# A change to a kernel

A Trainium2 kernel in raw Bass. Each change is traced through the code before it is run; then its result is given, and at the end why.

## The inputs

From the reference program:

~~~python
D_MODEL = 1024
BATCH = 1
SEQ = 512
DEPTH = 2
GRID_W = 64
CTX_LEN = 256
EPS = 1e-6
N_MIXERS = 3
POOL_SLOT, ATTN_SLOT, SGU_SLOT = 0, 1, 2
N_POOL_LAYERS = len(range(POOL_SLOT, DEPTH, N_MIXERS))
N_ATTN_LAYERS = len(range(ATTN_SLOT, DEPTH, N_MIXERS))
N_SGU_LAYERS = len(range(SGU_SLOT, DEPTH, N_MIXERS))
CTX_LAST_READER = max([i for i in range(DEPTH) if i % N_MIXERS == ATTN_SLOT], default=-1)
POOL_WINDOWS = (2, 4, 8, 16)
POOL_GROUPS = len(POOL_WINDOWS)
POOL_CH = D_MODEL // POOL_GROUPS
HEAD_DIM = 64
N_Q_HEADS = D_MODEL // HEAD_DIM
N_KV_HEADS = 4
Q_PER_KV = N_Q_HEADS // N_KV_HEADS
Q_DIM = N_Q_HEADS * HEAD_DIM
KV_DIM = N_KV_HEADS * HEAD_DIM
QKV_DIM = Q_DIM + 2 * KV_DIM
ROPE_THETA = 10000.0
ROPE_AXIS_DIM = HEAD_DIM // 2
Q_BLOCK = 128
CHUNK = 128
SGU_WIDTH = D_MODEL
SGU_CH = 128
SGU_GROUPS = SGU_WIDTH // SGU_CH
N_EXPERT_GROUPS = 4
EXPERTS_PER_GROUP = 4
N_EXPERTS = N_EXPERT_GROUPS * EXPERTS_PER_GROUP
TOPK_IN_GROUP = 2
D_EXPERT = 256
def setup_inputs(seed=0):
    out = dict(first_inputs(seed))
    for name, value in second_inputs(seed + 1).items():
        if name != "x":
            out[name + "_2"] = value
    return out
def setup_inputs(seed=0):
    import zlib
    import numpy as np
    out = dict(_drawn_inputs(seed))
    spreads = {}
    factors = {'norm1_g': 4.539,
     'pool_ls': 3.415,
     'attn_qg': 8.0,
     'attn_kg': 8.0,
     'moe_brg': 20.754,
     'moe_bre': 37.401,
     'norm2_g': 6.733,
     'pool_b': 3.188,
     'ffn_conv_b_2': 20.933,
     'norm_gains_2': 4.614}
    for name, (base, spread) in spreads.items():
        noise = np.random.default_rng([zlib.crc32(name.encode()), seed]).standard_normal(out[name].shape)
        drawn = base * np.exp(spread * noise) if base else spread * noise
        out[name] = __import__('jax').numpy.asarray(drawn.astype(out[name].dtype))
    for name, factor in factors.items():
        out[name] = (out[name] * factor).astype(out[name].dtype)
    return out
~~~

## The kernel

This version passes the check below. Parts that the changes do not touch are left out, as marked.

~~~python
import numpy as np
# ... lines 2 to 7 stand in the diff
ALU = mybir.AluOpType
ACT = mybir.ActivationFunctionType
AX = mybir.AxisListType
NB0, NB1 = 27, 23
EPS = 1e-6
NEG = -1e30
CELL = 2048
CELLS = 9
VEC = {}
CST = {}
def _lay(table, names):
    at = 0
    for name, n in names:
        table[name] = (at, n)
        at += n
    return at
NVEC = _lay(VEC, [("cc", 16), ("bmod", 96), ("n1g", 16), ("n2g", 16), ("poolb", 8), ("poolls", 8),
                  ("qg", 1), ("kg", 1), ("ng", 64), ("convw", 264), ("convb", 88), ("wr", 320), ("br", 2)])
# ... lines 26 to 29 left out
def build(nc, A):
    def phase(n):
        PHASES.append((n,int(nc.get_next_instruction_name().split('-')[1])))
    class Mark:
        def __init__(self, sem, key, val):
            self.sem, self.key, self.val = sem, key, val
    class Engine:
        def __init__(self, eng, name):
            self.eng, self.name, self.sem, self.n, self.seen = eng, name, nc.alloc_semaphore("s_" + name), 0, {}
        def w(self, *marks):
            for m in marks:
                if m is not None and self.seen.get(m.key, 0) < m.val:
                    self.eng.wait_ge(m.sem, m.val)
                    self.seen[m.key] = m.val
            return self
        def d(self, ins):
            ins.then_inc(self.sem, 1)
            self.n += 1
            return Mark(self.sem, self.name, self.n)
        def last(self):
            return Mark(self.sem, self.name, self.n)
    class Dma:
        def __init__(self, name):
            self.sem, self.name, self.n = nc.alloc_semaphore("d_" + name), "d_" + name, 0
        def d(self, ins):
            ins.then_inc(self.sem, 16)
            self.n += 16
            return Mark(self.sem, self.name, self.n)
# ... lines 58 to 60 left out
    pe, dve, act, pool = (Engine(nc.tensor, "pe"), Engine(nc.vector, "dve"), Engine(nc.scalar, "act"),
                          Engine(nc.gpsimd, "pool"))
    sp = Engine(nc.sync, "sp")
    T, V, S, G, Y = nc.tensor, nc.vector, nc.scalar, nc.gpsimd, nc.sync
    def join(*extra):
# ... lines 66 to 86 stand in the diff
    def VC(name, i=0, n=None):
        a, m = VEC[name]
        return vec[:, a + i:a + i + (m - i if n is None else n)]
    def W(off, *shape):
        n = 1
        for s in shape:
            n *= s
        assert off + n <= NW, (off, shape)
        v = work[:, off:off + n]
        names = "abcd"[:len(shape)]
        if len(shape) > 1:
            v = v.rearrange("p (%s) -> p %s" % (" ".join(names), " ".join(names)),
                            **{c: s for c, s in zip(names[1:], shape[1:])})
        return v
    def view(base, off, *shape):
        n = 1
        for s in shape:
            n *= s
        v = base[:, off:off + n]
        names = "abcd"[:len(shape)]
        if len(shape) > 1:
            v = v.rearrange("p (%s) -> p %s" % (" ".join(names), " ".join(names)),
# ... lines 109 to 114 stand in the diff
    class Unit:
        def __init__(self, src, n, reg=None):
            k = -(-n // CELL)
# ... lines 118 to 126 stand in the diff
                cell_free[i] = None
            self.ap = ring[:, self.c * CELL:self.c * CELL + n]
            self.m = cell_sem[self.c].next()
            sp_list.append((waits, self.ap, src, cell_sem[self.c].sem, reg))
        def v(self, *shape):
            return view(ring, self.c * CELL, *shape)
# ... lines 133 to 139 stand in the diff
    m_v = d_v.d(S.dma_start(vec[:, :], A["vec"]))
    m_c = d_c.d(S.dma_start(cst[:, :], A["cst"]))
    m_sc = dve.d(V.memset(sc[:, :, :], 0.0))
    m_sc = act.w(m_v, m_sc).d(S.activation(sc[:, :, 0:2], VC("cc").rearrange("p (k s) -> p k s", s=2), ACT.Silu))
    for e in (pe, dve, act, pool):
        e.w(m_c, m_v)
    xm, hm = [[[] for _ in range(8)] for _ in range(2)], [[] for _ in range(8)]
    def load_x():
        for X, src, q, s in ((XL, "xT", d_x, 0), (XC, "ctxT", d_xc, 1)):
            m = q.next()
            sp_list.append(([], X[:, :, :], A[src].rearrange("(c p) n -> p c n", p=128), q.sem, None))
            for c in range(8):
                xm[s][c] = [m]
    ident = C("ident")
    identb = sb("identb", 128, BF16)
    negm = sb("negm", 512, BF16)
# ... lines 156 to 160 left out
    def adaln_step(layer, n, b):
# ... lines 162 to 174 left out
        cols = PS[:, b, 128:256].rearrange("p (j s) -> p j s", s=32)[:, :, 0:2]
        bias = VC("bmod", layer * 48 + 4 * n, 4).unsqueeze(2).to_broadcast([128, 4, 2])
        bank[b] = [dve.w(m).d(V.tensor_tensor(mod[:, layer, 4 * n:4 * n + 4, :], cols, bias, ALU.add))]
# ... lines 178 to 191 left out
    sq_use, rs_use, sq_n = [None] * 4, [None, None], [0]
    def rstd(src, n, s, ready):
        phase('rstd')
        G = n // 128
# ... lines 196 to 209 left out
        bank[s] = [m]
# ... lines 211 to 219 left out
    def modulated(layer, k, out, streams, rs_=None):
        if rs_ is None:
            rs_ = {s: stats(s) for s in streams}
        marks = {}
        dve.w(pe.last(), act.last(), dve.last())
        for s in streams:
# ... lines 226 to 228 left out
            for c in range(8):
                o = out(c, s)
                m1 = dve.w(m).d(V.scalar_tensor_tensor(
# ... lines 232 to 238 left out
    HL = HB[:, 0:4096].rearrange("p (c n) -> p c n", n=512)
    def pool_mixer(rs_, filler):
        phase('pool_mixer')
        PH = HB[:, :].rearrange("p (c n) -> p c n", n=800)
        pads = [PH[:, :, 0:8], PH[:, :, 520:536], PH[:, :, 792:800]]
        for a in pads:
            mz = dve.d(V.memset(a, 0.0))
# ... lines 246 to 251 left out
        for g in range(4):
            h = 1 << g
            src = PH[:, 2 * g:2 * g + 2, :]
# ... lines 255 to 258 left out
            for st in range(g + 1):
                d = 1 << st
                dst = (Sa, Sb)[st % 2]
                m = dve.w(m).d(V.tensor_tensor(dst[:, :, 0:n - d], src[:, :, 0:n - d], src[:, :, d:n], ALU.add))
                n -= d
                src = dst
            dve.w(m)
            for s, (a, o, L) in enumerate(((8, 0, 512), (536, 512, 256))):
# ... lines 267 to 270 left out
                for at, t, k in ((0, 0, h), (8, L - h + 1, h - 1)):
# ... lines 272 to 274 left out
                    m1 = dve.d(V.tensor_tensor(tmp, src[:, :, a - h + t:a - h + t + k],
# ... lines 276 to 279 left out
            for mo in range(2):
                c = 2 * g + mo
                for s, (o, L, X) in enumerate(((0, 512, XL), (512, 256, XC))):
                    b = 2 + (2 * c + s) % 4
                    pe.w(*bank[b])
                    for k in range(2):
                        i = mm(PS[:, b, 0:L], w[:, g, k, mo * 128:(mo + 1) * 128], PT[:, 2 * g + k, o:o + L],
                               k == 0, k == 1)
                    mp = pe.d(i)
                    y = W(9600 + (s * 2 + c % 2) * 512, L)
                    ma = act.w(mp, prev).d(S.activation(y, PS[:, b, 0:L], ACT.Identity,
                                                        scale=plv[:, 0, c, s:s + 1], bias=plv[:, 1, c, s:s + 1]))
# ... lines 292 to 296 left out
        u.free(pe.last())
    XS, YS = A["xs"], A["ys"]
    d_xs0 = Dma("xs0")
    d_sc = [Dma(f"sc{i}") for i in range(12)]
# ... lines 301 to 309 stand in the diff
        m = dve.w(*after).d(V.memset(z, 0.0))
        act.w(m)
        zero_mark.append(d_xs0.d(S.dma_start(XS.rearrange("(b p) n -> p b n", p=128),
                                             z.unsqueeze(1).to_broadcast([128, NB0, 1024]))))
    def moe(layer, nt, NB, filler):
        phase('moe')
        streams = (0, 1) if nt == 6 else (0,)
        H = HT if nt == 6 else HL
        mh = modulated(layer, 1, lambda c, s: H[:, c, 0:512] if s == 0 else H[:, c, 512:768], streams)
        htok = W(0, 6, 1024)
        mt = []
        lt = W(6144, 768)
        segs = ((0, 512, 4), (512, 256, 5))[:len(streams)]
        wr = VC("wr", layer * 160, 160).rearrange("p (k e) -> p k e", e=20)
# ... lines 324 to 347 left out
        at = [6912]
# ... lines 349 to 357 left out
        L = new(nt, 20)
        chain = [dve.w(m_l).d(V.tensor_copy(L, PS[:, 6, 0:nt * 20].rearrange("p (t e) -> p t e", e=20)))]
        bank[6] = [chain[0]]
# ... lines 361 to 383 left out
        step(V.scalar_tensor_tensor(out=e2, in0=O1, scalar=-3e38, in1=ein, op0=ALU.mult, op1=ALU.add))
# ... lines 385 to 420 left out
        bank[4] = bank[5] = [chain[0]]
# ... lines 422 to 454 left out
        def load(b):
            q = d_xs[b % 3]
            m = q.next()
            sp_list.append(([*sc_marks, xs_use.get(b - 3)], xs[b % 3], XS[b * 128:(b + 1) * 128, :], q.sem, None))
# ... lines 459 to 489 left out
        def down(b):
# ... lines 491 to 499 left out
            ms = []
            for hf in range(2):
# ... lines 502 to 506 left out
                dst = yb[b % 2][:, hf * 512:(hf + 1) * 512]
                if hf:
                    mk = dve.w(m, y_use.get(b - 2)).d(V.tensor_copy(dst, PS[:, k, :]))
                else:
                    mk = act.w(m, y_use.get(b - 2)).d(S.activation(dst, PS[:, k, :], ACT.Copy))
# ... lines 512 to 536 left out
        use = [None, None]
        tm = []
        for t in range(nt):
            gm = []
            pool.w(use[t % 2])
            for i in range(2):
                n = 2 * (t % 2) + i
                gm.append(d_ga[n].d(G.indirect_dma_start(
                    gb[n], None, YS[:, :], bass.IndirectOffsetOnAxis(slot[:, i, t:t + 1].bitcast(U32), 0))))
            n = 2 * (t % 2)
            m = dve.w(gm[0]).d(V.tensor_scalar(ytok[:, t, :], gb[n], gate[:, 0, t:t + 1], None, ALU.mult))
            use[t % 2] = dve.w(gm[1], m).d(V.scalar_tensor_tensor(
                out=ytok[:, t, :], in0=gb[n + 1], scalar=gate[:, 1, t:t + 1], in1=ytok[:, t, :],
                op0=ALU.mult, op1=ALU.add))
            tm.append(use[t % 2])
        for c in range(8):
            for s in streams:
                X, ts_ = ((XL, range(4)), (XC, range(4, 6)))[s]
                b = (c % 2) * 2 + s
                pe.w(*bank[b], *[tm[t] for t in ts_])
                for i, t in enumerate(ts_):
                    q = T.transpose(PS[:, b, i * 128:(i + 1) * 128], ytok[:, t, c * 128:(c + 1) * 128], ident)
                m = pe.d(q)
                n = len(ts_) * 128
                bank[b] = [dve.w(m).d(V.scalar_tensor_tensor(
                    out=X[:, c, :], in0=PS[:, b, 0:n], scalar=mod[:, layer, 40 + c, s:s + 1], in1=X[:, c, :],
# ... lines 563 to 569 stand in the diff
        st = W(o + 1536 + 3072, 2, 2, 3)
        p_use, t_use, pm, tmk = [None, None], {}, {}, {}
        rot = [0]
        def chain(u, h):
            p, t = units_[u]
            m = scores(p, t, h)
            s3 = PS[:, 2 * h:2 * h + 2, :].rearrange("p a n -> p (a n)")[:, 0:768]
            x = st[:, u % 2, h, :]
            P = Pb[h]
            if bias is not None:
                b1, b2 = bias(p, t, h)
# ... lines 581 to 585 left out
            m2 = act.w(m1, p_use[h]).d(S.activation(P, s3, ACT.Exp, bias=x[:, 0:1], accum_out=x[:, 1:2]))
# ... lines 587 to 590 left out
        def turn(u, h):
            mk = []
            for i in range(2):
# ... lines 594 to 600 left out
                dst = Tb[u % 2][h][:, 3 * i:3 * i + 3, :].rearrange("p a n -> p (a n)")
                if i == 0:
                    k = act.w(m, t_use.get(u - 2)).d(S.activation(dst, PS[:, b, 0:384], ACT.Copy))
                else:
                    k = dve.w(m, t_use.get(u - 2)).d(V.tensor_copy(dst, PS[:, b, 0:384]))
                bank[b] = [k]
                mk.append(k)
            p_use[h] = m
            tmk[(u, h)] = mk
        def pv(u):
            p, t = units_[u]
            if t == 0:
                pe.w(*bank[6])
            pe.w(*tmk[(u, 0)], *tmk[(u, 1)])
            for n in range(6):
                for h in range(2):
                    i = mm(PS[64 * h:64 * h + 64, 6, t * 128:(t + 1) * 128], values(p, t, n, h), Tb[u % 2][h][:, n, :],
# ... lines 618 to 630 stand in the diff
                chain(u + 1, 1)
            pv(u)
    d_rope = Dma("rope")
    def attention():
        phase('attention')
        mh = modulated(1, 0, lambda c, s: HT[:, c, 0:512] if s == 0 else HT[:, c, 512:768], (0, 1))
        Q = W(0, 8, 512)
        K = W(4096, 4, 768)
        Vt = W(7168, 6, 256)
        rope = W(8704, 2, 512)
        m_rope = d_rope.d(S.dma_start(rope, A["rope"]))
        o = 9728
        sq = [W(o + i * 512, 512) for i in range(2)]
        rr = [W(o + 1024 + i * 512, 512) for i in range(2)]
        kn = [W(o + 2048 + i * 512, 512) for i in range(2)]
        t1 = [W(o + 3072 + i * 512, 512) for i in range(2)]
        qs = W(o + 4096, 1)
        mz = dve.d(V.memset(K, 0.0))
        mq = dve.d(V.tensor_scalar(qs, VC("qg"), 0.125, None, ALU.mult))
        count = [0]
        hold = {}
        def head_norm(m, b, n, g, with_rope, outs):
# ... lines 653 to 657 left out
            m2 = pe.d(mm(PS[:, 2 + i, 0:n], C("blk"), sq[i][:, 0:n], True, True))
# ... lines 659 to 684 left out
        for c in range(2):
            for s, (a, n) in enumerate(((0, 512), (512, 256))):
# ... lines 687 to 692 left out
                mk = head_norm(m, s, n, VC("kg"), s == 0, [(K[pr, h, a:a + n], pr) for pr, h in halves])
# ... lines 694 to 702 left out
        for n in range(2):
# ... lines 704 to 706 left out
            for j in range(4):
# ... lines 708 to 712 left out
                mk = head_norm(m, b, 512, qs, True, [(Q[:, 4 * n + j, :], slice(0, 128))])
            u.free(m)
        join()
        OT = HL
        def scores(p, t, h):
            kv = 2 * (p // 4) + h
            pe.w(*bank[2 * h], *bank[2 * h + 1])
            q = Q[:, p, t * 128:(t + 1) * 128]
            mm(PS[:, 2 * h, :], q, K[:, kv, 0:512], True, True)
            return pe.d(mm(PS[:, 2 * h + 1, 0:256], q, K[:, kv, 512:768], True, True))
        def values(p, t, n, h):
# ... lines 724 to 730 stand in the diff
            u = Unit(A["wo"][n], 4096)
            w = u.v(8, 512)
            pe.w(u.m)
            for j in range(4):
                c, b = 4 * n + j, j % 2
                pe.w(*bank[b])
                for k in range(8):
                    i = mm(PS[:, b, :], w[:, k, j * 128:(j + 1) * 128], OT[:, k, :], k == 0, k == 7)
                m = pe.d(i)
                bank[b] = [dve.w(m).d(V.scalar_tensor_tensor(
                    out=XL[:, c, :], in0=PS[:, b, :], scalar=mod[:, 1, 16 + c, 0:1], in1=XL[:, c, :],
# ... lines 742 to 761 stand in the diff
        R, m = rstd(lambda c: HL[:, c, :], 512, 0, hm)
        for c in range(8):
            t = sq[:, c % 2, :]
            dve.w(m, an_use[c % 2], sq_use[c % 2])
            m1 = dve.d(V.scalar_tensor_tensor(
                out=t, in0=HL[:, c, :], scalar=VC("ng", (i * 4 + n) * 8 + c, 1), in1=R,
                op0=ALU.mult, op1=ALU.mult))
            y = t
            if permuted:
                y = y.rearrange("p (r l) -> p l r", r=4)
                x = XL[:, c, :].rearrange("p (l r) -> p l r", r=4)
            else:
                x = XL[:, c, :]
# ... lines 775 to 801 stand in the diff
        for i in range(2):
            for h in range(2):
# ... lines 804 to 847 stand in the diff
            i2 = j % 2
            q, k = q2[i2], k2[i2][h]
            pe.w(*qk_m[j], *bank[b0], *bank[b0 + 1], *bank[b0 + 2])
            for n in range(4):
                s = slice(n * 128, n * 128 + 128)
# ... lines 853 to 856 left out
            qk_use[j] = m
            z = PS[:, b0:b0 + 3, :].rearrange("p a n -> p (a n)")[:, 0:1280]
            t, s_ = Tz[h], Sp[h]
            m1 = act.w(m, tz_use.get(h)).d(S.activation(t, z, ACT.Abs))
            m1 = act.w(m1).d(S.activation(t, t, ACT.Exp, scale=-1.0))
            m1 = act.w(m1).d(S.activation(t, t, ACT.Ln, bias=1.0))
            m2 = dve.w(m1, sp_use.get(h)).d(V.scalar_tensor_tensor(out=s_, in0=z, scalar=0.0, in1=t, op0=ALU.max,
# ... lines 864 to 868 left out
        def sums(j, h):
# ... lines 870 to 883 left out
            sp_use[h] = m
# ... lines 885 to 889 left out
            a_m[h] = (m1,)
        def pv(j):
            pe.w(mV, *a_m[0], *a_m[1], *bank[7])
            o = [PS[64 * h:64 * h + 64, 7, :] for h in range(2)]
            def v(n, h):
                return Vt[:, n, (2 * j + h) * 64:(2 * j + h) * 64 + 64]
            for n in range(4):
                for h in range(2):
                    mm(o[h][:, n * 128:n * 128 + 128], v(n, h), Tz[h][:, n * 128:n * 128 + 128], n == 0, False)
            for n, a, c, L in ((0, 512, 128, 384), (1, 1024, 256, 256), (2, 896, 384, 128)):
                for h in range(2):
# ... lines 901 to 907 stand in the diff
            head(j, 1)
            if j + 1 < 8:
                qk(j + 1)
# ... lines 911 to 923 stand in the diff
        m1 = d_tab.d(S.dma_start(oh[0:33, :], A["onehot"]))
        m2 = d_tab.d(S.dma_start(rel[0:33, :], A["rel"]))
        pe.w(m2)
        b = 0
        at = 0
        ms = []
        for g, n in ((0, 1792), (1, 256), (2, 256)):
            for c in range(0, n, 512):
                L = min(512, n - c)
                pe.w(*bank[b])
                m = pe.d(mm(PS[0:8, b, 0:L], rel[0:33, g * 8:g * 8 + 8], oh[0:33, at:at + L], True, True))
                ms.append(act.w(m).d(S.activation(tb[0:8, g, c:c + L], PS[0:8, b, 0:L], ACT.Copy)))
                bank[b] = [ms[-1]]
                at += L
                b += 1
        TAB = A["tab"]
        act.w(ms[-1])
        at = 0
        for g, n in ((0, 1792), (1, 256), (2, 256)):
            m_tab = d_tab.d(S.dma_start(TAB[:, at:at + n], tb[0:8, g, 0:n]))
            at += n
        join(m_tab)
        Vt = W(0, 3, 4, 512)
# ... lines 947 to 1036 stand in the diff
                for s in range(2):
# ... lines 1038 to 1049 stand in the diff
                                                                 bias=VC("convb", i * 44 + ch, 1)))
                    for tap in (1, 0):
                        d = 2 - tap
                        m = dve.w(m, mp).d(V.scalar_tensor_tensor(
                            out=y[:, d:512], in0=PS[:, b, 0:512 - d], scalar=cw(tap), in1=y[:, d:512],
                            op0=ALU.mult, op1=ALU.add))
                    bank[b] = [m]
# ... lines 1057 to 1075 stand in the diff
    load_x()
    for n in range(4, 9):
        adaln_step(0, n, 6 + n % 2)
    rs_ = {s: stats(s) for s in range(2)}
    for n in range(9, 12):
# ... lines 1081 to 1087 left out
        for n in range(8, 12):
            adaln_step(1, n, 7)
        adaln_end(1)
    pool_mixer(rs_, early)
# ... lines 1092 to 1097 stand in the diff
    ffn(1)
    d_out = Dma("out")
    for q in range(2):
        act.w(*[m for c in range(4 * q, 4 * q + 4) for m in xm[0][c]])
        m = d_out.d(S.dma_start(A["out"].rearrange("(c p) n -> p c n", p=128)[:, 4 * q:4 * q + 4, :],
                                XL[:, 4 * q:4 * q + 4, :]))
    act.w(m)
    for waits, dst, src, sem, reg in sp_list:
        sp.w(*waits)
        if reg is not None:
            table, b, mk = reg
            sp.w(mk)
            r = Y.value_load(table[0:1, b:b + 1], min_val=0, max_val=31)
            src = src[bass.ds(r, 1), :, :].rearrange("a p n -> (a p) n")
        Y.dma_start(dst, src).then_inc(sem, 16)
def _cols(v):
    return np.ascontiguousarray(np.asarray(v).reshape(-1, 128).T)
def _tiles(w, n):
    K, N = w.shape
    return np.ascontiguousarray(w.reshape(K // 128, 128, N // n, n).transpose(2, 1, 0, 3).reshape(N // n, 128, -1))
# ... lines 1118 to 1181 left out
def kernel(**inputs):
    import concourse.bacc as _bacc
    from concourse.bass_utils import run_bass_kernel_spmd as _run
    I = {k: np.asarray(v) for k, v in inputs.items()}
# ... lines 1186 to 1210 left out
    sbqk = sbw[:, 0:2].transpose(0, 2, 1, 3).reshape(1024, 2048)
    dw = I["dil_w_qkv_2"][0].reshape(1024, 3, 3, 4, 128)
    dqk = dw[:, 0:2].transpose(0, 3, 2, 1, 4).reshape(1024, 3072)
    wg = np.concatenate([I["moe_wg"], I["moe_wu"]], -1).reshape(32, 8, 128, 512).transpose(0, 2, 1, 3)
    wd = I["moe_wd"].reshape(32, 2, 128, 1024).transpose(0, 2, 1, 3)
    fu = I["ffn_w_up_2"].reshape(2, 1024, 2, 22, 128).transpose(0, 1, 3, 2, 4).reshape(2, 1024, 5632)
    fd = I["ffn_w_down_2"]
    arrays = {
        "vec": vec, "cst": cst, "rope": rope, "onehot": onehot,
        "rel": np.concatenate([I["rel_bias_2"], np.ones((1, 24), np.float32)]),
        "xT": I["x"][0].T, "ctxT": I["ctx"][0].T,
        "wmod": np.stack([_tiles(I["w_mod"][i], 512) for i in range(2)]),
        "poolw": I["pool_w"][0].reshape(4, 2, 128, 256).transpose(2, 0, 1, 3).reshape(128, 2048),
        "wkv": _tiles(wqkv[:, 1024:], 512)[0], "wq": _tiles(wq, 512), "wo": _tiles(wo, 512),
        "wexp": np.concatenate([wg.reshape(32, 128, 4096), wd.reshape(32, 128, 2048)], -1),
        "sbv": _tiles(sbw[:, 2].reshape(1024, 1024), 512), "sbqk": _tiles(sbqk, 512),
        "sbo": _tiles(I["sb_w_o_2"][0], 512),
# ... lines 1228 to 1234 stand in the diff
    A = {k: nc.dram_tensor("in_" + k, list(v.shape), F32, kind="ExternalInput").ap() for k, v in arrays.items()}
    A["out"] = nc.dram_tensor("out_x", [1024, 512], F32, kind="ExternalOutput").ap()
    A["xs"] = nc.dram_tensor("xs", [NB0 * 128, 1024], F32, kind="Internal").ap()
    A["ys"] = nc.dram_tensor("ys", [NB0 * 128, 1024], F32, kind="Internal").ap()
    A["tab"] = nc.dram_tensor("tab", [8, 2304], F32, kind="Internal").ap()
    build(nc, A)
    r = _run(nc, [{"in_" + k: v for k, v in arrays.items()}], core_ids=[0])
    return np.ascontiguousarray(r.results[0]["out_x"].T)[None]
~~~

## The check

Each version is built for the chip and then run in the instruction-level simulator with its race detector on. The run must end, and the outputs must be finite and agree with the reference within bounds. A version can fail by a data race, a semaphore race, a deadlock, NaN or inf, wrong values, a read of memory that it has not written, or a refusal by the build. The simulator fills memory that was never written with NaN and refuses most reads of bytes that still belong to an earlier tile.

## Change 1, to the kernel above

~~~diff
--- before.py
+++ after.py
@@ -2,6 +2,7 @@
 import concourse.bass as bass
 from concourse import mybir
 F32 = mybir.dt.float32
+F32R = mybir.dt.float32r
 BF16 = mybir.dt.bfloat16
 I32 = mybir.dt.int32
 U32 = mybir.dt.uint32
@@ -66,21 +67,35 @@
         marks = [e.last() for e in (pe, dve, act, pool)]
         for e in (pe, dve, act, pool):
             e.w(*[m for m in marks if m.val], *extra)
+    where, top = {}, [16512]
+    def place(name, shape, dt, offset=None):
+        if offset is None:
+            n = 2 if dt == BF16 else 4
+            for k in shape[1:]:
+                n *= k
+            offset, top[0] = top[0], top[0] + n + -n % 32
+            assert top[0] <= 229344, (name, top[0])
+        where[name] = offset
+        return nc.alloc_sbuf_tensor_at(name, shape, dt, offset=offset)
     def sb(name, n, dt=F32):
-        return nc.alloc_sbuf_tensor(name, [128, n], dt)
+        return place(name, [128, n], dt)
     cst, vec = sb("cst", NCST), sb("vec", NVEC)
-    XL, XC = nc.alloc_sbuf_tensor("XL", [128, 8, 512], F32), nc.alloc_sbuf_tensor("XC", [128, 8, 256], F32)
-    HB = sb("HB", 6400)
+    XL = place("XL", [128, 8, 512], F32)
+    XH = sb("XH", 8448)
+    XC, HB = XH[:, 0:2048].rearrange("p (c n) -> p c n", n=256), XH[:, 2048:8448]
     ring = sb("ring", CELL * CELLS)
-    mod = nc.alloc_sbuf_tensor("mod", [128, 2, 48, 2], F32)
-    aff = nc.alloc_sbuf_tensor("aff", [128, 2, 2, 8, 2], F32)
-    plv = nc.alloc_sbuf_tensor("plv", [128, 2, 8, 2], F32)
-    sc = nc.alloc_sbuf_tensor("sc", [128, 8, 32], F32)
-    adrow = nc.alloc_sbuf_tensor("adrow", [128, 2, 128], F32)
-    sq = nc.alloc_sbuf_tensor("sq", [128, 4, 512], F32)
-    rs = nc.alloc_sbuf_tensor("rs", [128, 2, 128], F32)
-    NW = 15384
+    mod = place("mod", [128, 2, 48, 2], F32)
+    aff = place("aff", [128, 2, 2, 8, 2], F32)
+    plv = place("plv", [128, 2, 8, 2], F32)
+    sc = place("sc", [128, 8, 32], F32)
+    adrow = place("adrow", [128, 2, 128], F32)
+    sq = place("sq", [128, 4, 512], F32)
+    rs = place("rs", [128, 2, 128], F32)
+    NW = 15984
     work = sb("work", NW)
+    HS = place("HS", [128, 8, 2, 512], F32R, where["XH"])
+    RS = place("RS", [128, 5, 2, 1024], F32R, where["ring"] + 4 * CELL * 4)
+    OR = place("OR", [128, 8, 512], F32R, where["work"] + 4096 * 4)
     PS = nc.alloc_psum_tensor("PS", [128, 8, 512], F32)
     def C(name):
         return cst[:, CST[name][0]:CST[name][0] + CST[name][1]]
@@ -109,6 +124,7 @@
                             **{c: s for c, s in zip(names[1:], shape[1:])})
         return v
     cell_free = [[] for _ in range(CELLS)]
+    ring_cells = [CELLS]
     cell_sem = [Dma(f"ring{i}") for i in range(CELLS)]
     sp_list = []
     ring_at = [0]
@@ -118,9 +134,10 @@
             at = ring_at[0]
             if k == 3:
                 at += -at % 3
-            if at % CELLS + k > CELLS:
-                at += CELLS - at % CELLS
-            self.c, self.k = at % CELLS, k
+            R = ring_cells[0]
+            if at % R + k > R:
+                at += R - at % R
+            self.c, self.k = at % R, k
             ring_at[0] = at + k
             waits = [m for i in range(self.c, self.c + k) for m in cell_free[i]]
             for i in range(self.c, self.c + k):
@@ -133,7 +150,25 @@
         def free(self, *marks):
             for i in range(self.c, self.c + self.k):
                 cell_free[i] = list(marks)
+    piece_n, piece_cells = [0], [5]
+    class Piece:
+        def __init__(self, src, ready):
+            self.i = piece_n[0] % piece_cells[0]
+            piece_n[0] += 1
+            old = cell_free[4 + self.i]
+            cell_free[4 + self.i] = None
+            a = src.shape[1]
+            self.hi, self.lo = [RS[:, self.i, x, :].rearrange("p (a n) -> p a n", a=a) for x in range(2)]
+            m = act.w(ready, *old).d(S.activation(self.hi, src, ACT.Copy))
+            self.m = dve.w(m, ready, *old).d(V.tensor_tensor(self.lo, src, self.hi.bitcast(F32), ALU.subtract))
+            self.read = (m, self.m)
+        def free(self, *marks):
+            cell_free[4 + self.i] = list(marks)
     bank = [[] for _ in range(8)]
+    def mm3(out, l, r, start, stop):
+        mm(out, l[0], r[0], start, False)
+        mm(out, l[0], r[1], False, False)
+        return mm(out, l[1], r[0], False, stop)
     def mm(out, l, r, start, stop):
         return T.matmul(out, l, r, start=start, stop=stop, skip_group_check=True)
     d_c, d_v, d_x, d_xc = Dma("c"), Dma("v"), Dma("x"), Dma("xc")
@@ -301,9 +336,9 @@
     d_xs = [Dma(f"xs_{i}") for i in range(3)]
     d_ys = [Dma(f"ys_{i}") for i in range(2)]
     d_ga = [Dma(f"ga{i}") for i in range(4)]
-    blk = nc.alloc_sbuf_tensor("blk", [128, 32], I32)
-    slot = nc.alloc_sbuf_tensor("slot", [128, 2, 6], I32)
-    gate = nc.alloc_sbuf_tensor("gate", [128, 2, 6], F32)
+    blk = place("blk", [128, 32], I32)
+    slot = place("slot", [128, 2, 6], I32)
+    gate = place("gate", [128, 2, 6], F32)
     zero_mark = []
     def clear_slots(after):
         z = W(NW - 1024, 1024)
@@ -563,7 +598,7 @@
                     op0=ALU.mult, op1=ALU.add))]
                 xm[s][c] = bank[b]
     xs_done = []
-    def softmax_units(units_, scores, bias, values, o, finish):
+    def softmax_units(units_, scores, bias, values, o, finish, before=None):
         phase('softmax_units')
         Pb = [W(o + i * 768, 768) for i in range(2)]
         Tb = [[W(o + 1536 + (2 * i + h) * 768, 6, 128) for h in range(2)] for i in range(2)]
@@ -618,13 +653,17 @@
                            n == 0, n == 5)
             t_use[u] = pe.d(i)
             if t == 3:
-                bank[6] = [finish(p, t_use[u])]
+                bank[6] = finish(p, t_use[u])
         N = len(units_)
+        if before is not None:
+            before(0)
         chain(0, 0)
         chain(0, 1)
         for u in range(N):
             turn(u, 0)
             if u + 1 < N:
+                if before is not None:
+                    before(u + 1)
                 chain(u + 1, 0)
             turn(u, 1)
             if u + 1 < N:
@@ -724,7 +763,7 @@
             kv = 2 * (p // 4) + h
             return Vt[:, n, kv * 64:kv * 64 + 64]
         def finish(p, m):
-            return act.w(m).d(S.activation(OT[:, p, :], PS[:, 6, :], ACT.Copy))
+            return [act.w(m).d(S.activation(OT[:, p, :], PS[:, 6, :], ACT.Copy))]
         softmax_units([(p, t) for p in range(8) for t in range(4)], scores, None, values, 9728, finish)
         join()
         for n in range(2):
@@ -742,20 +781,55 @@
                     op0=ALU.mult, op1=ALU.add))]
                 xm[0][c] = bank[b]
             u.free(m)
-    def normed(i, n, out):
+    def normed(i, n, permuted):
         phase('normed')
         R, m = stats(0)
-        dve.w(pe.last(), act.last(), dve.last())
+        ready = [m, pe.last(), act.last(), dve.last()]
+        ts = [None] * 8
+        def rest(c):
+            hm[c] = [act.w(ts[c], *ready).d(S.activation(HS[:, c, 0, :], sq[:, c % 4, :], ACT.Copy))]
+            hm[c].append(dve.w(*hm[c]).d(V.tensor_tensor(HS[:, c, 1, :], sq[:, c % 4, :],
+                                                         HS[:, c, 0, :].bitcast(F32), ALU.subtract)))
+            sq_use[c % 4] = hm[c][1]
         for c in range(8):
-            x, r = XL[:, c, :], R
-            o = out(c)
-            if len(o.shape) == 3:
-                x = x.rearrange("p (l r) -> p r l", r=4)
-                r = R.rearrange("p (l r) -> p r l", r=4)
-            m = dve.w(m).d(V.scalar_tensor_tensor(out=o, in0=x, scalar=VC("ng", (i * 4 + n) * 8 + c, 1), in1=r,
-                                                  op0=ALU.mult, op1=ALU.mult))
-            hm[c] = [m]
-        bank[2] = [m]
+            x, r, o = XL[:, c, :], R, sq[:, c % 4, :]
+            if permuted:
+                x, r = x.rearrange("p (l r) -> p r l", r=4), r.rearrange("p (l r) -> p r l", r=4)
+                o = o.rearrange("p (r l) -> p r l", r=4)
+            dve.w(*ready, sq_use[c % 4])
+            ts[c] = dve.d(V.scalar_tensor_tensor(out=o, in0=x, scalar=VC("ng", (i * 4 + n) * 8 + c, 1), in1=r,
+                                                 op0=ALU.mult, op1=ALU.mult))
+            if c:
+                rest(c - 1)
+        rest(7)
+        bank[2] = [ts[7]]
+    def hs(k, cols=slice(0, 512)):
+        return HS[:, k, 0, cols], HS[:, k, 1, cols]
+    def project(u, a, b):
+        p = Piece(u.v(8, 512)[:, :, a:a + 128], u.m)
+        pe.w(p.m, *bank[b])
+        for k in range(8):
+            pe.w(*hm[k])
+            i = mm3(PS[:, b, :], (p.hi[:, k, :], p.lo[:, k, :]), hs(k), k == 0, k == 7)
+        m = pe.d(i)
+        p.free(m)
+        return m, p.read
+    def project_rows(u, dst):
+        for q in range(4):
+            p = Piece(u.v(8, 512)[:, 2 * q:2 * q + 2, :], u.m)
+            for kk in range(2):
+                k = 2 * q + kk
+                pe.w(p.m, *hm[k])
+                for t in range(4):
+                    if k == 0:
+                        pe.w(*bank[4 + t])
+                    i = mm3(PS[:, 4 + t, :], hs(k, slice(t * 128, t * 128 + 128)), (p.hi[:, kk, :], p.lo[:, kk, :]),
+                            k == 0, k == 7)
+            m = pe.d(i)
+            p.free(m)
+        u.free(*p.read)
+        for t in range(4):
+            bank[4 + t] = [act.w(m).d(S.activation(dst(t), PS[:, 4 + t, :], ACT.Copy))]
     an_use = [None, None]
     def add_normed(i, n, permuted):
         phase('add_normed')
@@ -775,27 +849,37 @@
             xm[0][c] = [dve.w(m1).d(V.tensor_tensor(x, x, y, ALU.add))]
             an_use[c % 2] = sq_use[c % 2] = xm[0][c][0]
         bank[2] = [m1]
-    def project_out(name, kc, src):
+    def project_out(name, kc, src, om):
         phase('project_out')
         per = 1 if kc == 4 else 2
         for n in range(per):
             u = Unit(A[name][n] if per == 2 else A[name], 4096)
             w = u.v(kc, 4096 // kc)
-            pe.w(u.m)
-            for j in range(8 // per):
-                c, b = 8 // per * n + j, j % 2
-                pe.w(*bank[b])
-                for k in range(kc):
-                    i = mm(PS[:, b, :], w[:, k, j * 128:(j + 1) * 128], src[:, k, :], k == 0, k == kc - 1)
-                m = pe.d(i)
-                hm[c] = bank[b] = [act.w(m).d(S.activation(HL[:, c, :], PS[:, b, :], ACT.Copy))]
-            u.free(m)
+            L = 1024 // kc
+            for a in range(0, 4096 // kc, L):
+                p = Piece(w[:, :, a:a + L], u.m)
+                for j in range(L // 128):
+                    c = 8 // per * n + a // 128 + j
+                    b = c % 2
+                    pe.w(p.m, *bank[b])
+                    s = slice(j * 128, j * 128 + 128)
+                    for k in range(kc):
+                        pe.w(*om[k])
+                        i = mm3(PS[:, b, :], (p.hi[:, k, s], p.lo[:, k, s]), src(k), k == 0, k == kc - 1)
+                    m = pe.d(i)
+                    hm[c] = bank[b] = [act.w(m).d(S.activation(HL[:, c, :], PS[:, b, :], ACT.Copy))]
+                p.free(m)
+            u.free(*p.read)
+    def two_parts(hi, lo, src, *ready):
+        m = act.w(*ready).d(S.activation(hi, src, ACT.Copy))
+        return [m, dve.w(m).d(V.tensor_tensor(lo, src, hi.bitcast(F32), ALU.subtract))]
     def stick():
         phase('stick')
-        normed(0, 0, lambda c: HL[:, c, :])
+        piece_cells[0] = 3
+        normed(0, 0, False)
         Vt = W(0, 4, 1024)
-        OT = W(4096, 8, 512)
-        q2 = [XC[:, 2 * i:2 * i + 2, :].rearrange("p a n -> p (a n)") for i in range(2)]
+        OL = RS[:, 3:5, :, :].rearrange("p a b n -> p (a b n)").rearrange("p (a n) -> p a n", n=512)
+        q2 = [sq[:, i, :] for i in range(2)]
         k2 = [[W(8192 + (2 * i + h) * 512, 512) for h in range(2)] for i in range(2)]
         Tz = [W(10240 + h * 1280, 1280) for h in range(2)]
         Sp = [W(12800 + h * 1280, 1280) for h in range(2)]
@@ -804,44 +888,28 @@
                 mz = dve.d(V.memset(k2[i][h], 0.0))
         for n in range(2):
             u = Unit(A["sbv"][n], 4096)
-            w = u.v(8, 512)
-            pe.w(u.m)
-            for t in range(4):
-                b = 6 + t % 2
-                pe.w(*bank[b])
-                for k in range(8):
-                    pe.w(*hm[k])
-                    i = mm(PS[:, b, :], HL[:, k, t * 128:(t + 1) * 128], w[:, k, :], k == 0, k == 7)
-                m = pe.d(i)
-                bank[b] = [act.w(m).d(S.activation(Vt[:, t, n * 512:(n + 1) * 512], PS[:, b, :], ACT.Copy))]
-            u.free(m)
+            project_rows(u, lambda t: Vt[:, t, n * 512:(n + 1) * 512])
         mV = act.last()
         unit = [None]
-        qk_m, qk_use, a_m, tz_use, sp_use = {}, {}, {}, {}, {}
+        qk_m, qk_use, a_m, tz_use, sp_use, om = {}, {}, {}, {}, {}, {}
+        ol_free = cell_free[7] + cell_free[8]
         def qk(j):
             if j % 2 == 0:
                 unit[0] = Unit(A["sbqk"][j // 2], 4096)
             u = unit[0]
-            w = u.v(8, 512)
             o = (j % 2) * 256
             i2 = j % 2
-            pe.w(u.m, *bank[6])
-            for k in range(8):
-                i = mm(PS[:, 6, :], w[:, k, o:o + 128], HL[:, k, :], k == 0, k == 7)
-            m = pe.d(i)
-            mq = act.w(m, qk_use.get(j - 2)).d(S.activation(q2[i2], PS[:, 6, :], ACT.Copy, scale=0.125))
+            m, rd = project(u, o, 6)
+            mq = act.w(m, qk_use.get(j - 2), *sq_use).d(S.activation(q2[i2], PS[:, 6, :], ACT.Copy, scale=0.125))
             bank[6] = [mq]
-            pe.w(mq)
-            for k in range(8):
-                i = mm(PS[:, 6, :], w[:, k, o + 128:o + 256], HL[:, k, :], k == 0, k == 7)
-            m = pe.d(i)
+            m, rd = project(u, o + 128, 6)
             ms = [mq]
             for h in range(2):
                 pr = slice(64 * h, 64 * h + 64)
                 ms.append(dve.w(m, mz, qk_use.get(j - 2)).d(V.tensor_copy(k2[i2][h][pr, :], PS[pr, 6, :])))
             bank[6] = ms
             if j % 2:
-                u.free(m)
+                u.free(*rd)
             qk_m[j] = ms
         def head(j, h):
             b0 = 3 * h
@@ -901,7 +969,7 @@
                     i = mm(o[h][:, c:c + L], v(n, h), Tz[h][:, a:a + L], False, n == 2)
             m = pe.d(i)
             tz_use[0] = tz_use[1] = m
-            bank[7] = [act.w(m).d(S.activation(OT[:, j, :], PS[:, 7, :], ACT.Copy))]
+            bank[7] = om[j] = two_parts(OR[:, j, :], OL[:, j, :], PS[:, 7, :], m, *(ol_free if j == 0 else []))
         qk(0)
         for j in range(8):
             head(j, 0)
@@ -911,13 +979,16 @@
             sums(j, 0)
             sums(j, 1)
             pv(j)
-        join()
-        project_out("sbo", 8, OT)
+        for i in range(2):
+            sq_use[i] = qk_use[7]
+        project_out("sbo", 8, lambda k: (OR[:, k, :], OL[:, k, :]), om)
+        cell_free[7] = cell_free[8] = [pe.last()]
         add_normed(0, 1, False)
     d_tab, d_raw = Dma("tab"), Dma("raw")
     def dilated():
         phase('dilated')
-        normed(1, 0, lambda c: HL[:, c, :].rearrange("p (r l) -> p r l", r=4))
+        piece_cells[0] = 2
+        normed(1, 0, True)
         oh = W(0, 2304)
         tb = W(2304, 3, 1792)
         rel = W(2304 + 5376, 24)
@@ -947,90 +1018,99 @@
         q3 = W(6144, 3, 512)
         k3 = W(7680, 3, 2, 512)
         raw = view(sq[:, :, :].rearrange("p a n -> p (a n)"), 0, 9, 128)
+        ZB = view(sq[:, :, :].rearrange("p a n -> p (a n)"), 1152, 2, 2, 128)
+        ZA = view(ring, 6 * CELL, 2, 7, 128)
         o = 10752
-        OT = XC[:, :, :].rearrange("p a n -> p (a n)").rearrange("p (a n) -> p a n", n=512)
-        Z = HB[:, 4096:6400].rearrange("p (h s l) -> p h s l", h=2, l=128)
+        OT = [RS[:, 3 + i, :, :].rearrange("p b n -> p (b n)").rearrange("p (a n) -> p a n", n=512) for i in range(2)]
         mz = dve.d(V.memset(k3, 0.0))
         for g in range(3):
             u = Unit(A["dilv"][g], 4096)
-            w = u.v(8, 512)
-            pe.w(u.m)
-            for t in range(4):
-                b = 6 + t % 2
-                pe.w(*bank[b])
-                for k in range(8):
-                    pe.w(*hm[k])
-                    i = mm(PS[:, b, :], HL[:, k, t * 128:(t + 1) * 128], w[:, k, :], k == 0, k == 7)
-                m = pe.d(i)
-                bank[b] = [act.w(m).d(S.activation(Vt[:, g, t, :], PS[:, b, :], ACT.Copy))]
-            u.free(m)
+            project_rows(u, lambda t: Vt[:, g, t, :])
         unit = [None]
-        raw_use = [None]
-        for j in range(4):
+        raw_use = [list(sq_use)]
+        k_use, z_use, om = [None], [list(cell_free[6])], {}
+        cell_free[6] = None
+        ot_free = cell_free[7] + cell_free[8]
+        raw_m = [None]
+        zm = {}
+        def fetch(j, h):
+            src = bass.AP(TAB.tensor, (2 * j + h) * 2304, [[1, 128], [256, 9], [1, 128]])
+            pool.w(m_tab, *raw_use[0])
+            raw_m[0] = d_raw.d(G.dma_start(raw, src))
+        def flip(j, h):
+            for i, (s0, ns, dst) in enumerate(((0, 4, ZA[:, h, 0:4, :]), (4, 3, ZA[:, h, 4:7, :]), (7, 2, ZB[:, h, :, :]))):
+                pe.w(raw_m[0], *bank[6 + i % 2])
+                m = pe.d(mm(PS[:, 6 + i % 2, 0:ns * 128], C("flip"), raw[:, s0:s0 + ns, :].rearrange("p s l -> p (s l)"),
+                            True, True))
+                mf = dve.w(m, *z_use[0]).d(V.tensor_copy(dst.rearrange("p s l -> p (s l)"), PS[:, 6 + i % 2, 0:ns * 128]))
+                bank[6 + i % 2] = [mf]
+            zm[h] = mf
+            raw_use[0] = [m]
+            if (j, h) != (3, 1):
+                fetch(j + h, 1 - h)
+        def before(u):
+            if u % 4:
+                return
+            j = u // 4
             for g in range(3):
                 n = 3 * j + g
                 if n % 2 == 0:
                     unit[0] = Unit(A["dilqk"][n // 2], 4096)
-                u = unit[0]
-                w = u.v(8, 512)
+                u_ = unit[0]
                 a = (n % 2) * 256
                 for qk in range(2):
                     b = 4 + qk
-                    pe.w(u.m, *bank[b])
-                    for k in range(8):
-                        i = mm(PS[:, b, :], w[:, k, a + qk * 128:a + qk * 128 + 128], HL[:, k, :], k == 0, k == 7)
-                    m = pe.d(i)
+                    m, rd = project(u_, a + qk * 128, b)
                     if qk == 0:
-                        bank[b] = [act.w(m).d(S.activation(q3[:, g, :], PS[:, b, :], ACT.Copy, scale=0.125))]
+                        bank[b] = [act.w(m, k_use[0]).d(S.activation(q3[:, g, :], PS[:, b, :], ACT.Copy, scale=0.125))]
+                        kq[0] = bank[b]
                     else:
                         for h in range(2):
                             pr = slice(64 * h, 64 * h + 64)
-                            mk = dve.w(m, mz).d(V.tensor_copy(k3[pr, g, h, :], PS[pr, b, :]))
+                            mk = dve.w(m, mz, k_use[0]).d(V.tensor_copy(k3[pr, g, h, :], PS[pr, b, :]))
                         bank[b] = [mk]
+                        kq[0] = kq[0] + [mk]
                 if n % 2:
-                    u.free(m)
-            for h in range(2):
-                src = bass.AP(TAB.tensor, (2 * j + h) * 2304, [[1, 128], [256, 9], [1, 128]])
-                act.w(raw_use[0])
-                mr = d_raw.d(S.dma_start(raw, src))
-                pe.w(mr)
-                for i, (s0, ns) in enumerate(((0, 4), (4, 4), (8, 1))):
-                    pe.w(*bank[i])
-                    m = pe.d(mm(PS[:, i, 0:ns * 128], C("flip"), raw[:, s0:s0 + ns, :].rearrange("p s l -> p (s l)"),
-                                True, True))
-                    mf = dve.w(m).d(V.tensor_copy(Z[:, h, s0:s0 + ns, :].rearrange("p s l -> p (s l)"),
-                                                  PS[:, i, 0:ns * 128]))
-                    bank[i] = [mf]
-                raw_use[0] = m
-            join()
-            def scores(p, t, h):
-                pe.w(*bank[2 * h], *bank[2 * h + 1])
-                s = slice(t * 128, (t + 1) * 128)
-                mm(PS[:, 2 * h, :], q3[:, 0, s], k3[:, 0, h, :], True, True)
-                mm(PS[:, 2 * h + 1, 0:128], q3[:, 1, s], k3[:, 1, h, s], True, False)
-                return pe.d(mm(PS[:, 2 * h + 1, 128:256], q3[:, 2, s], k3[:, 2, h, s], False, True))
-            def bias(p, t, h):
-                return (Z[:, h, 3 - t:7 - t, :].rearrange("p s l -> p (s l)"),
-                        Z[:, h, 7:9, :].rearrange("p s l -> p (s l)"))
-            def values(p, t, n, h):
-                g, c = ((0, n) if n < 4 else (n - 3, t))
-                return Vt[:, g, c, (2 * p + h) * 64:(2 * p + h) * 64 + 64]
-            def finish(p, m):
-                return act.w(m).d(S.activation(OT[:, p, :], PS[:, 6, :], ACT.Copy))
-            softmax_units([(j, t) for t in range(4)], scores, bias, values, o, finish)
-            join()
-        project_out("dilo", 4, OT)
+                    u_.free(*rd)
+                if g:
+                    flip(j, g - 1)
+        kq = [None]
+        def scores(p, t, h):
+            pe.w(*bank[2 * h], *bank[2 * h + 1], *kq[0])
+            s = slice(t * 128, (t + 1) * 128)
+            mm(PS[:, 2 * h, :], q3[:, 0, s], k3[:, 0, h, :], True, True)
+            mm(PS[:, 2 * h + 1, 0:128], q3[:, 1, s], k3[:, 1, h, s], True, False)
+            k_use[0] = pe.d(mm(PS[:, 2 * h + 1, 128:256], q3[:, 2, s], k3[:, 2, h, s], False, True))
+            return k_use[0]
+        def bias(p, t, h):
+            dve.w(zm[h])
+            return (ZA[:, h, 3 - t:7 - t, :].rearrange("p s l -> p (s l)"),
+                    ZB[:, h, :, :].rearrange("p s l -> p (s l)"))
+        def values(p, t, n, h):
+            g, c = ((0, n) if n < 4 else (n - 3, t))
+            return Vt[:, g, c, (2 * p + h) * 64:(2 * p + h) * 64 + 64]
+        def finish(p, m):
+            om[p] = two_parts(OT[0][:, p, :], OT[1][:, p, :], PS[:, 6, :], m, *(ot_free if p == 0 else []))
+            z_use[0] = [dve.last()]
+            return om[p]
+        fetch(0, 0)
+        softmax_units([(j, t) for j in range(4) for t in range(4)], scores, bias, values, o, finish, before)
+        cell_free[6] = [dve.last()]
+        for i in range(4):
+            sq_use[i] = dve.last()
+        project_out("dilo", 4, lambda k: (OT[0][:, k, :], OT[1][:, k, :]), om)
+        cell_free[7] = cell_free[8] = [pe.last()]
         add_normed(1, 1, True)
     def ffn(i):
         phase('ffn')
-        normed(i, 2, lambda c: HL[:, c, :])
+        piece_cells[0] = 5
+        normed(i, 2, False)
         F = W(0, 22, 512)
+        fm, f_use = {}, {}
         gu = [[W(11264 + (2 * k + s) * 512, 512) for s in range(2)] for k in range(2)]
         use = {}
         for n in range(11):
             u = Unit(A["ffnu"][i, n], 4096)
-            w = u.v(8, 512)
-            pe.w(u.m)
             for jj in range(2):
                 j = 2 * n + jj
                 ms = []
@@ -1038,12 +1118,7 @@
                     b = (2 * j + s) % 4
                     ch = 22 * s + j
                     y = gu[j % 2][s]
-                    pe.w(*bank[b])
-                    for k in range(8):
-                        pe.w(*hm[k])
-                        q = mm(PS[:, b, :], w[:, k, jj * 256 + s * 128:jj * 256 + s * 128 + 128], HL[:, k, :],
-                               k == 0, k == 7)
-                    mp = pe.d(q)
+                    mp, rd = project(u, jj * 256 + s * 128, b)
                     def cw(tap):
                         return VC("convw", (i * 3 + tap) * 44 + ch, 1)
                     m = act.w(mp, use.get(j - 2)).d(S.activation(y, PS[:, b, :], ACT.Identity, scale=cw(2),
@@ -1057,19 +1132,33 @@
                     ms.append(m)
                 g, uu = gu[j % 2]
                 m = act.w(ms[0]).d(S.activation(g, g, ACT.Silu))
-                use[j] = dve.w(m, ms[1]).d(V.tensor_tensor(F[:, j, :], g, uu, ALU.mult))
-            u.free(mp)
-        join()
+                fm[j] = use[j] = dve.w(m, ms[1]).d(V.tensor_tensor(F[:, j, :], g, uu, ALU.mult))
+            u.free(*rd)
+        up = pe.last()
+        for k in range(22):
+            if k % 4 == 0:
+                L = min(4, 22 - k)
+                u = Unit(A["ffnd"][i][:, k * 1024:(k + L) * 1024], L * 1024)
+            p = Piece(u.v(L, 1024)[:, k % 4:k % 4 + 1, :], u.m)
+            f = (HS[:, k % 8, 0, :], HS[:, k % 8, 1, :])
+            m2 = two_parts(*f, F[:, k, :], fm[k], up, f_use.get(k - 8))
+            pe.w(p.m, *m2)
+            for c in range(8):
+                if k == 0:
+                    pe.w(*bank[c])
+                s = slice(c * 128, c * 128 + 128)
+                q = mm3(PS[:, c, :], (p.hi[:, 0, s], p.lo[:, 0, s]), f, k == 0, k == 21)
+                if k == 21:
+                    hm[c] = [pe.d(q)]
+            m = f_use[k] = pe.d(q) if k < 21 else hm[7][0]
+            p.free(m)
+            if k % 4 == L - 1:
+                u.free(*p.read)
         for c in range(8):
-            u = Unit(A["ffnd"][i, c], 2816)
-            w = u.v(22, 128)
-            b = 4 + c % 2
-            pe.w(u.m, *bank[b])
-            for k in range(22):
-                q = mm(PS[:, b, :], w[:, k, :], F[:, k, :], k == 0, k == 21)
-            m = pe.d(q)
-            u.free(m)
-            hm[c] = bank[b] = [act.w(m).d(S.activation(HL[:, c, :], PS[:, b, :], ACT.Copy))]
+            if c % 2:
+                hm[c] = bank[c] = [dve.w(m, *hm[c]).d(V.tensor_copy(HL[:, c, :], PS[:, c, :]))]
+            else:
+                hm[c] = bank[c] = [act.w(m, *hm[c]).d(S.activation(HL[:, c, :], PS[:, c, :], ACT.Copy))]
         add_normed(i, 3, False)
     for n in range(4):
         adaln_step(0, n, 6 + n % 2)
@@ -1092,6 +1181,7 @@
     moe(0, 6, NB0, late)
     attention()
     moe(1, 4, NB1, None)
+    ring_cells[0], ring_at[0] = 4, 0
     stick()
     ffn(0)
     dilated()
@@ -1228,7 +1318,7 @@
         "dilv": _tiles(dw[:, 2].reshape(1024, 1536), 512), "dilqk": _tiles(dqk, 512),
         "dilo": _tiles(I["dil_w_o_2"][0], 1024)[0],
         "ffnu": np.stack([_tiles(fu[i], 512) for i in range(2)]),
-        "ffnd": np.stack([_tiles(fd[i], 128) for i in range(2)]),
+        "ffnd": fd.reshape(2, 22, 128, 1024).transpose(0, 2, 1, 3).reshape(2, 128, 22528),
     }
     arrays = {k: np.ascontiguousarray(v) for k, v in arrays.items()}
     nc = _bacc.Bacc("TRN2", target_bir_lowering=False, num_devices=1)
~~~

### Trace

1. Hunks in order.
- `F32R` is added. `place` gives explicit offsets from 16512, with an assert at 229344.
- `XC` and `HB` become views of `XH`. `HS` overlays `XH`, `RS` overlays ring cells 4 to 8, and `OR` overlays `work` 4096 to 8191. `NW` becomes 15984.
- `Unit` wraps at `ring_cells`. `Piece` and `mm3` are new.
- `blk`, `slot` and `gate` go through `place`.
- `softmax_units` gains `before`, and `finish` returns a list. Attention's `finish` is wrapped to match.
- `normed` writes `HS` through `sq`. `project`, `project_rows` (banks 4 to 7) and `two_parts` are new, and `project_out` works in pieces.
- `stick`: `q2` moves to `sq`, the output goes to `OR`/`OL`, and a `join` goes.
- `dilated`: `raw` and `ZB` sit in `sq`, `ZA` in cell 6, `OT` in cells 7 and 8. One `softmax_units` call covers 16 units, and `flip` uses banks 6 and 7.
- `ffn`: down projection over 8 banks, with a new `ffnd` layout. `ring_cells` becomes 4 before `stick`.

2. Overlay sizes. `HS` is 8·2·512 = 8192 words, inside `XH` at 8448. `RS` is 5·2·1024·4 = 40960 bytes, five cells of 8192. `OR` is 4096 words at 4096; in `stick`, `Vt` ends at 4096 and `k2` starts at 8192. `ZA` is 1792 words in a 2048-word cell. `raw` takes 1152 words of `sq` and `ZB` the next 512, of 2048. The full SBUF total needs `NCST`, which is left out.

3. Can `HL` (`XH` 2048 to 6143) be written while `HS` is still read? In `project_out`, ACT writes `HL` after `m`, a later PE mark than every `project` read. In `ffn`, both evacuations wait on the last `m`. The next `normed` holds `HS` writes behind `ready = [m, pe.last(), act.last(), dve.last()]`, which follows the `HL` reads. The Trainium skill's TensorE page says matmuls complete in program order, so these marks cover the reads.

4. `Piece`: ACT writes `hi` and DVE writes `lo` after `dve.w(m, ready, *old)`. PE waits on `self.m`, which carries ACT's mark with it. `Unit` is freed with the last piece's `read` pair, which is later on both engines than all earlier pieces. Shapes: 8·128, 2·512, 4·256 and 1·1024 all give 1024. Operands of `mm3` are F32R tensors in SBUF, and outputs are fp32 PSUM within one bank.

5. Ring with 4 cells. Each two-cell unit is freed before the next but one; `dilqk` units are taken at even `n` and freed at odd `n`. `ffnd` units are 2,2,2,2,2,1 cells; at k=20, L=2, and `k % 4 == L - 1` fires at k=21. Every wait names a mark handed out earlier, and SP's loads keep the order of `sp_list`, so no cycle appears.

6. `normed` rotation: at c=4 it waits `sq_use[0]`, set by `rest(0)` at c=1. At c=7 it waits `sq_use[3]`, set by `rest(3)` at c=4. `rest(7)` follows the loop. `q2` writes wait `*sq_use`, and after `pv(7)` the slots receive `qk_use[7]`. Ordered.

7. `stick` outputs: `two_parts` makes ACT wait `m` and `ol_free`, then DVE waits ACT. `bank[7]` receives both marks, and `project_out` waits `om[k]`, so dropping `join` is covered there.

8. `ffn`: `two_parts(..., fm[k], up, f_use.get(k - 8))` protects `HS[k % 8]`. At k=0 PE waits `bank[c]` for all eight banks. At k=21 `hm[7][0]` is the last mark, and both evacuators wait on it.

9. `fetch`/`flip` order: `fetch(0,0)`, `flip(0,0)`, `fetch(0,1)`, `flip(0,1)`, `fetch(1,0)`, and so on to `flip(3,1)`, which fetches nothing. Each fetch waits for the PE mark of the preceding flip, so one `d_raw` transfer is in flight. `m_tab` is awaited too.

10. Is bank 6 free when `flip` uses it? `flip` writes `PS[:, 6 + i % 2, 0:ns * 128]`: i=0 bank 6 columns 0 to 511, i=1 bank 7 columns 0 to 383, i=2 bank 6 columns 0 to 255. `pv` gathers one head pair in `PS[64*h:64*h+64, 6, t*128:(t+1)*128]` over four units, and only `if t == 3` reads it out.

11. Loop run by hand. `before(0)` precedes everything: harmless. u=0, 1 and 2 end with `pv(0)`, `pv(1)`, `pv(2)`, filling bank 6 columns 0 to 383 for pair 0. At u=3 the order is `turn(3,0)`, `before(4)`, `chain(4,0)`, `turn(3,1)`, `chain(4,1)`, `pv(3)`. `4 % 4 == 0`, so `before(4)` runs `flip(1,0)` and `flip(1,1)` before `pv(3)`.

12. Does a wait stop it? `pe.w(*bank[6])` sees only marks of `flip(0,1)`, because `pv` updates `bank[6]` only at t=3. The flip matmuls use start=True and overwrite three unread results. `pv(3)` then rewrites only columns 384 to 511, and `finish(0)` copies the whole bank. Columns 0 to 255 hold slots 7 and 8 of pair 1, head 1; columns 256 to 383 hold slot 2. The same recurs at `before(8)` and `before(12)`; pair 3 survives.

13. Is this a detected race instead? The overwrite is PE after PE, in queue order. DVE reads flipped bank 6 before its copy in `turn(3,1)`, and `pv(3)` waits `*tmk[(3, 1)]`, so that read is ordered as well. The fault is deterministic corruption.

14. What values land there? The slots are bias tables built from `rel` with an appended row of ones, which is the form of a mask row, and `NEG = -1e30` is printed. The host lines filling `onehot` are left out, so the mask's size is not shown. If it is `NEG`, `OT` holds about -1e30. `project_out` then gives huge finite numbers, and the mean-square in `rstd` squares them past fp32's range, near 3.4e38, to inf. With a mild mask the result is finite and wrong. `rstd`'s inner lines are also left out.

15. Weighing. Earlier phases close on printed waits. The loss of bank 6 is certain on every schedule, for three of four head pairs. The forecast is failure in `dilated`, most likely first met as a non-finite value when masked bias entries standing in for attention output are squared. Plain wrong values are the close alternative.

Verdict before the run: it produces NaN or inf (chance of passing: 4 in 100).

### Result

The version produced NaN or inf.

~~~text
NonfiniteError: dt.float32@XH_52_set+2048:[[8448, 128], [1, 512]]_acted has 49024 nonfinite elements, 74.8046875%
~~~

## Trying a fix

Step 12 found this fault. The first 512 words of `XH` from +2048 are `HL[:, 0, :]`; 49024 is 128 partitions times 383 columns, 74.8046875% of 65536, closely matching its overwritten bank 6 columns 0 to 383. `flip` needs banks already emptied, such as `before`'s 4 and 5.

~~~diff
--- before.py
+++ after.py
@@ -1040,9 +1040,9 @@
         def flip(j, h):
             for i, (s0, ns, dst) in enumerate(((0, 4, ZA[:, h, 0:4, :]), (4, 3, ZA[:, h, 4:7, :]), (7, 2, ZB[:, h, :, :]))):
-                pe.w(raw_m[0], *bank[6 + i % 2])
-                m = pe.d(mm(PS[:, 6 + i % 2, 0:ns * 128], C("flip"), raw[:, s0:s0 + ns, :].rearrange("p s l -> p (s l)"),
+                pe.w(raw_m[0], *bank[4 + i % 2])
+                m = pe.d(mm(PS[:, 4 + i % 2, 0:ns * 128], C("flip"), raw[:, s0:s0 + ns, :].rearrange("p s l -> p (s l)"),
                             True, True))
-                mf = dve.w(m, *z_use[0]).d(V.tensor_copy(dst.rearrange("p s l -> p (s l)"), PS[:, 6 + i % 2, 0:ns * 128]))
-                bank[6 + i % 2] = [mf]
+                mf = dve.w(m, *z_use[0]).d(V.tensor_copy(dst.rearrange("p s l -> p (s l)"), PS[:, 4 + i % 2, 0:ns * 128]))
+                bank[4 + i % 2] = [mf]
             zm[h] = mf
             raw_use[0] = [m]
~~~

Bank 6 then belongs to `pv` alone until `finish`. Banks 4 and 5 hold only projections and likely turned tiles, each with its evacuation emitted and its mark in `bank` before `flip` waits on it, so no result is pending there and no cycle appears. No space is added. `ZA` is rewritten after the DVE reads, through the pieces' marks. What remains is a second fault in `dilated` or the last `ffn`, which this one could have hidden. Chance of passing: 87 in 100.

The patched version passed the check.

The run confirms that moving `flip` off bank 6 cures the fault in the simulator; the patched version was not run on a chip. The flips keep their place inside the loop, but now take turns with the projections on banks 4 and 5 and leave bank 7 unused by them. Which banks the turned tiles use rests on left-out lines of `turn`, so that part of the try is not shown by the printed code.

## Why change 1 failed

The columns of a PSUM bank that hold a result gathered over several units must have no other writer until they are emptied. A list such as `bank[6]`, which `pv` marks only at `t == 3`, cannot keep one out. The rule comes from the code. Before the change the flips used banks 0 to 2, ahead of each pair's `softmax_units` and with a `join()` between. The Trainium skill's PSUM page says that a start matmul overwrites its output elements and that writes land in issue order, so a chip would be harmed too (not run).

The trace in hindsight. The forecast was right, by the right cause, and the patched version's pass bears it out. Steps 10 to 12 decided it, and they hold: `flip` in bank 6 between `pv(2)` and `pv(3)`, with `bank[6]` marked by `pv` only at `t == 3`. Step 14 had to leave the mask's size open, since the `onehot` lines and `rstd`'s inner lines are left out. The first result settles that doubt for non-finite over finite wrong values.

To carry over. When a setup step that used a PSUM bank before a loop is moved inside it, check whether the bank it uses there is still part-filled: a free-list mark set only at the last unit guards nothing in between.
